# A change to a kernel

A Trainium2 kernel in raw Bass. Each change is traced through the code before it is run; then its result is given, and at the end why.

## The inputs

From the reference program:

~~~python
D_MODEL = 1024
BATCH = 1
SEQ = 1024
DEPTH = 1
DEC_BATCH = 8
DEC_SEQ = 1
PAST_LEN = 512
PAGE_SIZE = 128
D_MIX = D_MODEL
D_GROUP = D_MIX // 4
HEAD_DIM = D_GROUP // 4
H_FOX = D_GROUP // HEAD_DIM
H_NSA = D_GROUP // HEAD_DIM
G_NSA = 2
H_MEM = D_GROUP // HEAD_DIM
D_FOX = H_FOX * HEAD_DIM
D_NSA = H_NSA * HEAD_DIM
D_POOL = D_GROUP
D_MEMX = H_MEM * HEAD_DIM
KV_NSA = G_NSA * HEAD_DIM
POOL_WINDOWS = (2, 4, 8, 16)
N_POOL_GROUPS = len(POOL_WINDOWS)
POOL_GW = D_POOL // N_POOL_GROUPS
POOL_BUF = max(POOL_WINDOWS) - 1
N_MEM = 256
NSA_BLOCK = 64
NSA_TOPN = 16
NSA_WINDOW = 512
NSA_CMP_HID = 256
Q_BLOCK = 128
FGT_BIAS_MEAN = 3.0
RMS_EPS = 1e-6
NEG_INF = -1e30
FORCE_SCORE = 1e4
D_IN = 3 * D_FOX + H_FOX + D_NSA + 6 * KV_NSA + 3 * H_NSA + D_POOL + D_MEMX + D_MIX
kernel_name = "hymba_fox_nsa_pool_decoder_step"
F32 = jnp.float32
_drawn_inputs = setup_inputs
def setup_inputs(seed: int = 0) -> dict:
    key = jax.random.key(seed)
    k = jax.random.split(key, 24)
    n_pages = PAST_LEN // PAGE_SIZE
    n_used = DEC_BATCH * n_pages
    n_phys = n_used + max(1, n_used // 4)
    w_buf = min(NSA_WINDOW, PAST_LEN)
    def nrm(kk, shape, s=1.0):
        return s * jax.random.normal(kk, shape, F32)
    return {
        "x_prompt": nrm(k[0], (BATCH, SEQ, D_MODEL)),
        "x_sample": nrm(k[1], (DEC_BATCH, DEC_SEQ, D_MODEL)),
        "cache_fox_kv": nrm(k[2], (DEPTH, n_phys, PAGE_SIZE, 2, H_FOX, HEAD_DIM)),
        "cache_fox_lf": jax.nn.log_sigmoid(FGT_BIAS_MEAN + nrm(k[3], (DEPTH, n_phys, PAGE_SIZE, H_FOX))),
        "cache_nsa_kv": nrm(k[4], (DEPTH, n_phys, PAGE_SIZE, 4, G_NSA, HEAD_DIM)),
        "state_nsa_win": nrm(k[5], (DEPTH, DEC_BATCH, w_buf, 2, G_NSA, HEAD_DIM)),
        "state_pool": nrm(k[6], (DEPTH, DEC_BATCH, POOL_BUF, D_POOL)),
        "cache_mem_kv": nrm(k[7], (DEPTH, DEC_BATCH, N_MEM, 2, H_MEM, HEAD_DIM)),
        "page_table": jax.random.permutation(k[8], n_phys)[:n_used].reshape(DEC_BATCH, n_pages).astype(jnp.int32),
        "mem_prompt": nrm(k[9], (BATCH, N_MEM, D_MODEL)),
        "norm_g": 1.0 + nrm(k[10], (DEPTH, D_MODEL), 0.05),
        "w_in": nrm(k[11], (DEPTH, D_MODEL, D_IN), D_MODEL ** -0.5),
        "b_fgt": FGT_BIAS_MEAN + nrm(k[12], (DEPTH, H_FOX), 0.5),
        "nsa_pe": nrm(k[13], (DEPTH, 2, NSA_BLOCK, HEAD_DIM), 0.1),
        "nsa_w1": nrm(k[14], (DEPTH, 2, NSA_BLOCK * HEAD_DIM, NSA_CMP_HID), (NSA_BLOCK * HEAD_DIM) ** -0.5),
        "nsa_w2": nrm(k[15], (DEPTH, 2, NSA_CMP_HID, HEAD_DIM), (NSA_CMP_HID / 2.0) ** -0.5),
        "pool_w": nrm(k[16], (DEPTH, N_POOL_GROUPS, POOL_GW, POOL_GW), POOL_GW ** -0.5),
        "pool_scale": 1.0 + nrm(k[17], (DEPTH, D_POOL), 0.1),
        "w_mem_kv": nrm(k[18], (DEPTH, D_MODEL, 2 * D_MEMX), D_MODEL ** -0.5),
        "w_out": nrm(k[19], (DEPTH, D_MIX, D_MODEL), D_MIX ** -0.5),
        "final_g": 1.0 + nrm(k[20], (D_MODEL,), 0.05),
    }
def setup_inputs(seed=0):
    import zlib
    import numpy as np
    out = dict(_drawn_inputs(seed))
    spreads = {}
    factors = {'cache_fox_lf': 4.847, 'nsa_pe': 4.883}
    for name, (base, spread) in spreads.items():
        noise = np.random.default_rng([zlib.crc32(name.encode()), seed]).standard_normal(out[name].shape)
        drawn = base * np.exp(spread * noise) if base else spread * noise
        out[name] = jnp.asarray(drawn.astype(out[name].dtype))
    for name, factor in factors.items():
        out[name] = (out[name] * factor).astype(out[name].dtype)
    return out
~~~

## The kernel

This version passes the check below. Parts that the changes do not touch are left out, as marked.

~~~python
from contextlib import ExitStack
import concourse.bass as bass
from concourse import mybir
F32 = mybir.dt.float32
F32R = mybir.dt.float32r
BF16 = mybir.dt.bfloat16
I32 = mybir.dt.int32
ALU = mybir.AluOpType
ACT = mybir.ActivationFunctionType
AX = mybir.AxisListType
P = 128
D = 1024
KC = D // P
T = 1024
NB = 8
TT = T + NB
NQ = T // P
H = 4
DH = 64
# ... lines 20 to 22 left out
PAST = 512
NPG = PAST // P
NMEM = 256
WIN_T = 512 // P
CH = TT // 3
BLK = 64
NCB = T // BLK
SCB = PAST // BLK
SLOPES = [2.0 ** (-8.0 * (h + 1) / H) for h in range(H)]
POOLW = (2, 4, 8, 16)
R_PROMPT = 2 * NCB
R_ALL = R_PROMPT + 2 * NB * SCB
NJ = BLK // 2
C_FOXQ, C_FOXK, C_FOXV, C_F = 0, 256, 512, 768
# ... lines 37 to 42 stand in the diff
         ("ks", 0, C_NSAKV + 256), ("vs", 0, C_NSAKV + 384), ("kw", 0, C_NSAKV + 512), ("vw", 0, C_NSAKV + 640),
         ("pool", 0, C_POOL), ("pool", 1, C_POOL + 128)]
# ... lines 45 to 51 stand in the diff
QNI = {"foxq": 0, "nsaq": 4, "memq": 8}
O_SLOT = [0, 2, 3, 1]
def attention_units():
# ... lines 55 to 57 left out
    win = [("win", h, i, max(0, i - WIN_T), min(i, WIN_T) + 1) for i in range(NQ) for h in range(H)]
    both = [u for a, b in zip(sel, win) for u in (a, b)]
    return mem, fox, both
MEM_U, FOX_U, NSA_U = attention_units()
UNITS = MEM_U + FOX_U + NSA_U
G0 = [0]
for _u in UNITS:
    G0.append(G0[-1] + (_u[4] + 3) // 4)
# ... lines 66 to 84 stand in the diff
    return (g + 1) // 2
def odd(g):
    return g // 2
def build(nc, x_p, x_s, c_fox, c_lf, c_nsa, st_win, st_pool, c_mem, ptab, mem_p, norm_g, w_in, b_f, pe_, w1,
# ... lines 89 to 91 left out
    with ExitStack() as ctx:
        def sb(name, shape, dt=F32):
            return ctx.enter_context(nc.sbuf_tensor(name, shape, dt))
# ... lines 95 to 102 stand in the diff
        AUG = sb("AUG", [P, 8, TT])
        XT = sb("XT", [P, TT])
        NAT = sb("NAT", [P, NQ * 512])
        VW = sb("VW", [P, NQ * P])
        KW = sb("KW", [P, 4 * P])
        PP = sb("PP", [P, 4 * 1024])
        OB = sb("OB", [P, 4096 + NJ * (R_ALL + 1)])
        ident = sb("ident", [P, P])
        identb = sb("identb", [P, P], BF16)
        m_diag = sb("m_diag", [P, P], BF16)
# ... lines 113 to 120 stand in the diff
        stat = sb("stat", [P, 16])
        rms = sb("rms", [P, 32])
# ... lines 123 to 132 left out
        PLW = sb("PLW", [P, 2, DH])
        PLT = sb("PLT", [P, 2, NB])
        rcnt = sb("rcnt", [P, 2, 16])
        peb = sb("peb", [P, 2])
        cs = sb("cs", [P, 96])
        onesc = sb("onesc", [P, 1])
        SLC = sb("SLC", [P, 1])
        BC = sb("BC", [P, SCB])
        GC = sb("GC", [P, 2])
        E8 = sb("E8", [P, NB])
# ... lines 143 to 151 stand in the diff
        wol = HL[:, 0:KC * D].rearrange("p (k t) -> p k t", k=KC)
        mth, mtl = hh[:, :, T - NMEM:T], hl[:, :, T - NMEM:T]
        TH = WH[:, :, :, :].rearrange("p s k c -> p (s k c)")
# ... lines 155 to 159 left out
        FT = OB[:, 4096:4096 + NJ * (R_ALL + 1)].rearrange("p (j r) -> p j r", j=NJ)
        xr = OB[:, 0:4096].rearrange("p (s c) -> p s c", s=4)
        xn = OB[:, 4096:6144].rearrange("p (s c) -> p s c", s=2)
        gbc = OB[:, 6144:7168]
        pair = VW[:, :].rearrange("p (s a c) -> p s a c", s=4, a=2)
        w1s = PP[:, :].rearrange("p (s j e) -> p s j e", s=2, j=8)
        HS = KW[:, 0:2 * R_ALL].rearrange("p (a r) -> p a r", a=2)
        PS = ctx.enter_context(nc.psum_tensor("PS", [P, 8, 512], F32))
        def bk(i):
            return PS[:, i, :]
# ... lines 170 to 178 left out
        def xt_pairs(par, g):
            return XT[g * DH:(g + 1) * DH, 0:T].rearrange("p (n j r) -> p r n j", n=NCB, r=2)[:, par]
        def nat_place(what, j):
            return {"memk": (nat, P * j), "memv": (nat, 256 + P * j), "foxk": (nat, P * j),
# ... lines 183 to 195 stand in the diff
        s_gb = sem("s_gb")
        s_std = sem("s_std")
        s_sq = sem("s_sq")
        s_xn = sem("s_xn")
        s_itT = sem("s_itT")
        s_hi = sem("s_hi")
        s_lo = sem("s_lo")
        s_w = [sem(f"s_w{i}") for i in range(2)]
        s_wcp = sem("s_wcp")
        s_split = sem("s_split")
        s_proj = sem("s_proj")
        s_eva = sem("s_eva")
        s_evd = sem("s_evd")
        s_TA = sem("s_TA")
        s_TD = sem("s_TD")
        s_fA = sem("s_fA")
        s_fD = sem("s_fD")
# ... lines 213 to 219 left out
        s_on = sem("s_on")
        s_cst = sem("s_cst")
        s_pc = sem("s_pc")
# ... lines 223 to 252 left out
        s_ys = sem("s_ys")
        s_yo = sem("s_yo")
# ... lines 255 to 261 stand in the diff
        s_psum = sem("s_psum")
        s_psd = sem("s_psd")
# ... lines 264 to 289 left out
        X = OB[:, OT0:OT0 + PAST + 1]
# ... lines 291 to 295 left out
        mark = {}
        @block.tensor
        def _(pe):
# ... lines 299 to 327 left out
            def passes(out, lhs, rhs, k):
                mm(out, lhs[0], rhs[0], start=(k == 0), stop=False)
                mm(out, lhs[0], rhs[1], start=False, stop=False)
                return mm(out, lhs[1], rhs[0], start=False, stop=(k == KC - 1))
# ... lines 332 to 349 left out
            def taken(m):
                pe.wait_ge(s_eva, m + 1)
                pe.wait_ge(s_evd, DVE_TAKES[m + 1])
# ... lines 353 to 435 left out
            def pair_job(n, kind):
# ... lines 437 to 443 left out
                last.then_inc(s_TA if n % 2 == 0 else s_TD, 1)
                mark["pair", kind, n] = (s_TA, nA[0]) if n % 2 == 0 else (s_TD, nD[0])
            def compress(kind):
                out = job_d()
                tr(out[:, 0:NJ], pes[:, kind, :], ident[64:96, 64:96]).then_inc(s_TD, 1)
# ... lines 449 to 451 left out
                for c in range(4):
                    n = 4 * kind + c
                    pe.wait_ge(s_w1[n % 2], 16 * (n // 2 + 1))
                    for jj in range(8):
                        j = 8 * c + jj
                        for e in range(2):
                            last = mm(bk(e)[:, 0:R_ALL + 1], w1s[:, n % 2, jj, e * P:(e + 1) * P], FT[:, j, :],
                                      start=(j == 0), stop=(j == NJ - 1))
                    last.then_inc(s_w1u, 1)
            def compress_out(kind):
                pe.wait_ge(s_hs, kind + 1)
# ... lines 463 to 472 left out
                else:
# ... lines 474 to 479 left out
                    for g in range(2):
                        c0 = R_PROMPT + g * NB * SCB
                        for a in range(2):
                            last = mm(out[0:NB * SCB, 256 + g * DH:256 + (g + 1) * DH], HS[:, a, c0:c0 + NB * SCB],
# ... lines 484 to 496 stand in the diff
                for half in range(2):
                    out = job_d()
                    for t in range(4):
                        last = tr(out[0:H, t * P:(t + 1) * P], lf[:, 4 * half + t, :], ident[:, :])
                    last.then_inc(s_TD, 1)
# ... lines 502 to 508 stand in the diff
                        last = mm(out[:, (4 * i + h) * NCB:(4 * i + h + 1) * NCB],
                                  AUG[0:DH + 2, h, i * P:(i + 1) * P], KCa[:, h // 2, :], start=True, stop=True)
                last.then_inc(s_TD, 1)
            def cmp_turn():
                pe.wait_ge(s_cm, 1)
                for half in range(2):
# ... lines 515 to 517 left out
                    last.then_inc(s_TA if half == 0 else s_TD, 1)
            def cmp_out():
                jobs_taken()
                for q in range(4):
                    out = job_a() if q % 2 == 0 else job_d()
                    for a in range(2):
                        i = 2 * q + a
                        last = mm(out[:, a * 256:(a + 1) * 256], PP[:, 2048 + i * P:2048 + (i + 1) * P],
# ... lines 526 to 532 stand in the diff
                pe.wait_ge(s_pd, j + 1)
                for half in range(2):
                    for a in range(2):
# ... lines 536 to 540 left out
                        last.then_inc(s_TA if a == 0 else s_TD, 1)
# ... lines 542 to 551 left out
            JOBS = [("A", 0, [(pg, 0) for pg in range(4)]), ("D", 0, [(pg, 1) for pg in range(4)]),
# ... lines 553 to 674 left out
            for step, n in STEPS:
                if step == "item":
                    if n == 0:
                        pe.wait_ge(s_pc, 1)
# ... lines 679 to 685 left out
                elif step == "natural":
                    natural(n)
                elif step == "pair":
# ... lines 689 to 702 stand in the diff
                elif step == "forget":
                    forget_t()
                elif step == "compress":
# ... lines 706 to 727 left out
        def _(act):
            act1 = nc.scalar.activation
            nA, own = [0], [0]
            def link(ins):
                own[0] += 1
                ins.then_inc(s_a, 1)
                act.wait_ge(s_a, own[0])
# ... lines 735 to 738 left out
            def done(ins):
                ins.then_inc(s_fA, 1)
            def copy(out, in_, scale=None):
                if scale is None:
                    return act1(out, in_, ACT.Copy)
                return act1(out, in_, ACT.Copy, scale=scale)
            def square(i):
# ... lines 746 to 756 stand in the diff
            def hi(i):
                rows = NB if i == 10 else P
                act.wait_ge(s_itT, i + 1)
                src = PS[:, 2 * (i % 2):2 * (i % 2) + 2, :].rearrange("p a (k t) -> p (a k) t", k=4)[:, :, 0:rows]
                dst = mth[:, :, i * P:(i + 1) * P] if i < 2 else hh[:, :, (i - 2) * P:(i - 2) * P + rows]
                copy(dst, src).then_inc(s_hi, 1)
            def take(m):
                what, j, _ = TILES[m]
                s = m % 2
                act.wait_ge(s_proj, m + 1)
# ... lines 767 to 773 stand in the diff
                elif what == "memv":
                    if j:
                        act.wait_ge(s_TA, 3)
                        act.wait_ge(s_TD, 3)
                    copy(XT[0:DH, 0:NMEM], bk(4 + s)[0:DH, 0:NMEM]).then_inc(s_eva, 1)
                elif what in QNI:
                    copy(QNs[:, QNI[what] + 2 * j, :], news, SCALE)
                    copy(cut(AUG[0:DH, 2 * j, :]), src, SCALE).then_inc(s_eva, 1)
# ... lines 782 to 799 left out
            def attend(u0, u1):
                for u in [u0, u0 + 1] + list(range(u0 + 2, u1 + 2)):
                    if u < u1:
# ... lines 803 to 807 left out
                        act1(PP[:, (u % 2) * 1024:(u % 2) * 1024 + nk * P], flat(s0, nk), ACT.Exp,
                             bias=stat[:, u % 4:u % 4 + 1], accum_out=stat[:, 4 + u % 4:5 + u % 4]).then_inc(s_P, 1)
                    v = u - 1
                    if u0 <= v < u1:
                        for g in range(G0[v], G0[v + 1]):
                            if g % 2:
# ... lines 814 to 819 left out
                                copy(PP[:, o:o + n * P], bk(5)[:, 0:n * P]).then_inc(s_cA, 1)
# ... lines 821 to 828 stand in the diff
            const(PLW[:, :, :], pool_w[0].rearrange("(j a) c e -> (a c) j e", a=2))
            for a in range(2):
                const(PLS[a * DH:(a + 1) * DH, :, :],
# ... lines 832 to 842 stand in the diff
                    natural(n)
                elif step == "pair" and n % 2 == 0:
# ... lines 845 to 850 left out
                elif step == "gates":
                    act.wait_ge(s_fgv, 1)
                    act1(fga[:, :, 0:H], fga[:, :, 0:H], ACT.Exp, scale=-1.0)
                    act1(fga[:, :, H:16], FG[:, :, H:16], ACT.Exp, scale=-1.0).then_inc(s_fga, 1)
                    act.wait_ge(s_fga, 1)
                    act1(fga[:, :, 0:H], fga[:, :, 0:H], ACT.Ln, bias=1.0).then_inc(s_fga, 1)
                elif step == "compress":
                    act.wait_ge(s_eva, AT["vc" if n else "kc", 0] + 1)
                    if n:
                        act.wait_ge(s_w1u, 4)
                    for par in range(2):
                        last = copy(ft_prompt(par, 0), xt_pairs(par, 0))
                    last.then_inc(s_fta, 1)
                    act.wait_ge(s_w1u, 4 * (n + 1))
                    for a in range(2):
                        link(copy(peb[:, a:a + 1], bk(a)[:, R_ALL:R_ALL + 1]))
                    for a in range(2):
                        last = act1(HS[:, a, :], bk(a)[:, 0:R_ALL], ACT.Silu, bias=peb[:, a:a + 1])
                    last.then_inc(s_hs, 1)
                    if n == 0:
                        out = job()
                        copy(KCa[0:DH, :, :], out[0:DH, 0:R_PROMPT].rearrange("p (g n) -> p g n", g=2))
                        done(copy(KCs[:, :], out[:, 64:64 + NB * SCB]))
                elif step == "cmp_scores":
                    act.wait_ge(s_cmv, 1)
                    act1(PP[:, 0:512], PP[:, 0:512], ACT.Exp).then_inc(s_cma, 1)
# ... lines 877 to 935 left out
        def _(dve):
            v = nc.vector
            nD, own = [0], [0]
            def link(ins):
                own[0] += 1
                ins.then_inc(s_v, 1)
                dve.wait_ge(s_v, own[0])
# ... lines 943 to 946 left out
            def done(ins):
                ins.then_inc(s_fD, 1)
            def normalise(i):
                j = i - 2
                rows = NB if i == 10 else P
                dve.wait_ge(s_std, j + 1)
                dve.wait_ge(s_x[i % 4], 16 * (i // 4 + 1))
                if j == 0:
                    dve.wait_ge(s_gb, 16)
                if j >= 2:
                    dve.wait_ge(s_itT, i - 1)
                link(v.reciprocal(rms[0:rows, 16 + j:17 + j], rms[0:rows, 16 + j:17 + j]))
                v.scalar_tensor_tensor(out=xn[0:rows, j % 2, :], in0=xr[0:rows, i % 4, :],
                                       scalar=rms[0:rows, 16 + j:17 + j], in1=gbc[0:rows, :],
                                       op0=ALU.mult, op1=ALU.mult).then_inc(s_xn, 1)
            def lo(i):
# ... lines 963 to 967 left out
                else:
                    t = slice((i - 2) * P, (i - 2) * P + rows)
                    a, b = hh[:, :, t], hl[:, :, t]
# ... lines 971 to 977 stand in the diff
                src = PS[DH:P, 3 * s:3 * s + 3, 0:CH]
                news = PS[DH:P, 3 * s + 2, CH - NB:CH]
                cut = lambda ap: ap.rearrange("p (c t) -> p c t", c=3)
                if what == "memk":
                    last = v.tensor_copy(AUG[0:DH, 5 + 2 * j, 0:NMEM], bk(4 + s)[DH:P, 0:NMEM])
                elif what == "memv":
                    if j:
                        dve.wait_ge(s_TA, 3)
                        dve.wait_ge(s_TD, 3)
# ... lines 987 to 1031 left out
            def attend(u0, u1):
                negmax(u0)
                negmax(u0 + 1)
                for u in range(u0, u1):
                    for g in range(G0[u], G0[u + 1]):
                        if g % 2 == 0:
# ... lines 1038 to 1043 left out
                            v.tensor_copy(PP[:, o:o + n * P], bk(4)[:, 0:n * P]).then_inc(s_cD, 1)
                    if u > u0:
                        norm(u - 1)
                    if u + 2 < u1:
# ... lines 1048 to 1054 stand in the diff
                n = 15 + T
                def add(out, a, lo_, shift, rows=slice(0, P)):
# ... lines 1057 to 1066 left out
                for a, S_, w in parts:
# ... lines 1068 to 1070 left out
                    link(v.tensor_tensor(POOLD[r, j, 0:16], S_[r, 15:31], rcnt[r, j, :], ALU.mult))
                    last = v.tensor_tensor(POOLD[r, j, 0:16], POOLD[r, j, 0:16], U[r, 15:31], ALU.subtract)
# ... lines 1073 to 1097 stand in the diff
                    natural(n)
                elif step == "pair" and n % 2 == 1:
# ... lines 1100 to 1102 left out
                    done(v.tensor_copy(ft_cols(n % 8), out.rearrange("p (g n j) -> p g n j", g=2, n=8)))
                elif step == "attend":
# ... lines 1105 to 1112 stand in the diff
                    v.scalar_tensor_tensor(out=fga[:, :, 0:H], in0=lf[:, :, :], scalar=-1.0, in1=lf[:, :, :],
                                           op0=ALU.mult, op1=ALU.max).then_inc(s_fgv, 1)
                    dve.wait_ge(s_fga, 2)
                    v.scalar_tensor_tensor(out=lf[:, :, :], in0=lf[:, :, :], scalar=0.0, in1=fga[:, :, 0:H],
                                           op0=ALU.min, op1=ALU.subtract).then_inc(s_lf, 1)
                    link(v.tensor_scalar(fga[:, :, H:16], fga[:, :, H:16], 1.0, None, ALU.add))
                    v.reciprocal(fga[:, :, H:16], fga[:, :, H:16]).then_inc(s_gate, 1)
# ... lines 1120 to 1316 left out
        def _(pool):
            g = nc.gpsimd
            own = [0]
            def link(ins):
                own[0] += 1
                ins.then_inc(s_pb, 1)
                pool.wait_ge(s_pb, own[0])
            link(g.memset(ident[:, :], 0.0))
# ... lines 1325 to 1340 stand in the diff
                                 pattern=[[-1, P]], channel_multiplier=1))
            link(g.memset(m_win[:, :], 0.0))
# ... lines 1343 to 1365 left out
                        allow_small_or_imprecise_dtypes=True))
            link(g.memset(KCa[DH:DH + 2, :, :], 1.0))
# ... lines 1368 to 1391 stand in the diff
            win, wout = w_in[0], w_out[0]
            def load_x(i):
                src = mem_p[0, i * P:(i + 1) * P, :] if i < 2 else xs if i == 10 else xp[(i - 2) * P:(i - 1) * P, :]
                rows = NB if i == 10 else P
                if 4 <= i < 6:
                    sp.wait_ge(s_itT, i - 3)
                elif i >= 6:
                    sp.wait_ge(s_xn, i - 5)
                sp.dma_start(xr[0:rows, i % 4, :], src).then_inc(s_x[i % 4], 16)
            def load_w(m):
                if m >= 2:
                    sp.wait_ge(s_split, m - 1)
                if m >= NT:
                    src = wout[:, (m - NT) * P:(m - NT + 1) * P]
                else:
                    what, _, c = TILES[m]
                    src = (w_mem[0] if what in ("memk", "memv") else win)[:, c:c + P]
                sp.dma_start(WR[:, m % 2, :, :], src.rearrange("(k p) c -> p k c", p=P)).then_inc(s_w[m % 2], 16)
            def page(i):
                return sp.value_load(ptb[0:1, bass.ds(i, 1)], min_val=0, max_val=c_fox.shape[1] - 1)
            def load_pair(q):
                kind, n, half = q // 16, (q % 16) // 2, q % 2
                if q >= 4:
                    sem_, val = mark["pair", (q - 4) // 16, ((q - 4) % 16) // 2]
                    sp.wait_ge(sem_, val)
# ... lines 1417 to 1430 left out
            def jobs_done(step, n):
                a, d = mark[step, n]
                sp.wait_ge(s_fA, a)
                sp.wait_ge(s_fD, d)
# ... lines 1435 to 1439 left out
            for i, m in zip(range(4, 11), (2, 3, 4, 5, None, None, None)):
                load_x(i)
                if m is not None and m < 4:
                    load_w(m)
            load_w(4)
            load_w(5)
            sp.wait_ge(s_pt, 16)
            for q in range(4):
                load_pair(q)
            jobs_done("natural", 3)
            store_nat(o_memkv[0, 0].rearrange("(t p) a h d -> p t (a h d)", p=P), nat[:, 0:2, :])
            load_w(6)
            load_w(7)
            sp.wait_ge(s_lf, 1)
            sp.dma_start(o_lf[0, 0].rearrange("(t p) h -> p t h", p=P), lf[:, 0:NQ, :]).then_inc(s_st, 16)
            sp.dma_start(o_lf_s[0, :, 0, :], lf[0:NB, NQ, :]).then_inc(s_st, 16)
            load_w(8)
            sp.wait_ge(s_c, 1)
            sp.wait_ge(s_pc, 2)
            sp.dma_start(AUG[65:66, 0:4, 0:T], OB[0:H, 0:1024]).then_inc(s_aug, 16)
            sp.dma_start(AUG[64:65, 4:8, 0:T], OB[0:H, 1024:2048]).then_inc(s_aug, 16)
            for n in range(6):
                if n < 5:
# ... lines 1463 to 1469 stand in the diff
            load_w1(0)
            load_w1(1)
            load_w(14)
            load_w1(2)
            for q in range(16, 20):
                load_pair(q)
            load_w1(3)
            load_w1(4)
            load_w1(5)
            load_w(15)
            load_w(16)
            for q in range(20, 32):
                load_pair(q)
            load_w(17)
            load_w1(6)
            load_w1(7)
# ... lines 1486 to 1494 stand in the diff
            load_w(21)
            sp.wait_ge(s_on, len(UNITS))
            sp.wait_ge(s_nst, 80)
            for g, w in enumerate(POOLW):
                src = st_pool[0, :, 16 - w:15, g * DH:(g + 1) * DH]
                sp.dma_start(STP[g].rearrange("p (r c) -> p r c", c=DH), src).then_inc(s_stp, 16)
            load_w(22)
            sp.dma_start(o_pool_s[0, :, 0:14, :], st_pool[0, :, 1:15, :]).then_inc(s_st, 16)
            sp.dma_start(o_win_s[0, :, 0:511], st_win[0, :, 1:512]).then_inc(s_st, 16)
            for b in range(NB):
                for pg in range(NPG):
                    pn = page(NPG * b + pg)
                    sp.dma_start(LFP[pg * NB + b:pg * NB + b + 1, :],
                                 c_lf[0, bass.ds(pn, 1)].rearrange("o t h -> o (t h)")).then_inc(s_lfp, 16)
            load_w(23)
            jobs_done("pool_last", 1)
            sp.dma_start(o_pool[0, 0], poolp).then_inc(s_st, 16)
            for m in range(24, NT):
                load_w(m)
            def pages(b):
                return [page(b * NPG + pg) for pg in range(NPG)]
            def load_kv(b, br, kv, pn):
                if br in (0, 1):
                    for pg in range(NPG):
                        if br == 0:
                            dst = ring[:, 0, pg * 256:(pg + 1) * 256]
                            src = c_fox[0, bass.ds(pn[pg], 1), :, kv, :, :].rearrange("o t h d -> (o t) (h d)")
                        else:
                            dst = ring[:, 1, pg * P:(pg + 1) * P]
                            src = c_nsa[0, bass.ds(pn[pg], 1), :, 2 + kv, :, :].rearrange("o t g d -> (o t) (g d)")
                        sp.dma_start(dst, src).then_inc(s_kv[br], 16)
# ... lines 1526 to 1621 left out
~~~

## The check

Each version is built for the chip and then run in the instruction-level simulator with its race detector on. The run must end, and the outputs must be finite and agree with the reference within bounds. A version can fail by a data race, a semaphore race, a deadlock, NaN or inf, wrong values, a read of memory that it has not written, or a refusal by the build. The simulator fills memory that was never written with NaN and refuses most reads of bytes that still belong to an earlier tile.

## Change 1, to the kernel above

~~~diff
--- before.py
+++ after.py
@@ -37,6 +37,7 @@
 C_NSAQ, C_NSAKV, C_G, C_POOL, C_MEMQ, C_Z = 772, 1028, 1796, 1808, 2064, 2320
 TILES = [("memk", 0, 0), ("memk", 1, 128), ("memv", 0, 256), ("memv", 1, 384),
          ("memq", 0, C_MEMQ), ("memq", 1, C_MEMQ + 128),
+         ("gate", 0, C_F),
          ("foxq", 0, C_FOXQ), ("foxq", 1, C_FOXQ + 128), ("foxk", 0, C_FOXK), ("foxk", 1, C_FOXK + 128),
          ("foxv", 0, C_FOXV), ("foxv", 1, C_FOXV + 128),
          ("kc", 0, C_NSAKV), ("nsaq", 0, C_NSAQ), ("vc", 0, C_NSAKV + 128), ("nsaq", 1, C_NSAQ + 128),
@@ -45,7 +46,7 @@
 TILES += [("z", j, C_Z + 128 * j) for j in range(8)]
 NT = len(TILES)
 AT = {(w, j): m for m, (w, j, _) in enumerate(TILES)}
-DVE_TAKES = [sum(1 for w, _, _ in TILES[:m] if w != "z") for m in range(NT + 1)]
+DVE_TAKES = [sum(1 for w, _, _ in TILES[:m] if w not in ("z", "gate")) for m in range(NT + 1)]
 VSI = {("foxv", 0): 0, ("foxv", 1): 1, ("kc", 0): 2, ("vc", 0): 3, ("vs", 0): 4, ("vw", 0): 5,
        ("pool", 0): 6, ("pool", 1): 7}
 KNI = {"foxk": 0, "ks": 4, "kw": 6}
@@ -66,19 +67,19 @@
 STEPS = [("item", 0), ("item", 1), ("item", 2), ("item", 3), ("project", 0), ("item", 4),
          ("project", 1), ("natural", 0), ("item", 5), ("project", 2), ("natural", 1), ("item", 6),
          ("project", 3), ("natural", 2), ("item", 7), ("natural", 3), ("item", 8), ("item", 9), ("item", 10),
-         ("project", 4), ("project", 5), ("attend", 0),
-         ("gates", 0), ("project", 6), ("forget", 0), ("project", 7), ("pair", 0), ("project", 8), ("pair", 1),
-         ("project", 9), ("natural", 8), ("pair", 2), ("project", 10), ("natural", 9), ("pair", 3),
-         ("project", 11), ("natural", 10), ("pair", 4), ("natural", 11), ("pair", 5), ("pair", 6), ("pair", 7),
+         ("project", 4), ("project", 5), ("project", 6), ("attend", 0),
+         ("gates", 0), ("project", 7), ("forget", 0), ("project", 8), ("pair", 0), ("project", 9), ("pair", 1),
+         ("project", 10), ("natural", 9), ("pair", 2), ("project", 11), ("natural", 10), ("pair", 3),
+         ("project", 12), ("natural", 11), ("pair", 4), ("natural", 12), ("pair", 5), ("pair", 6), ("pair", 7),
          ("attend", 1),
-         ("project", 12), ("project", 13), ("natural", 12), ("compress", 0), ("project", 14), ("project", 15),
-         ("natural", 14)] + [("pair", 8 + n) for n in range(8)] + [
-         ("compress", 1), ("project", 16), ("cmp_scores", 0), ("project", 17), ("natural", 16), ("project", 18),
-         ("natural", 17), ("cmp_turn", 0), ("project", 19), ("natural", 18), ("cmp_out", 0), ("natural", 19),
+         ("project", 13), ("project", 14), ("natural", 13), ("compress", 0), ("project", 15), ("project", 16),
+         ("natural", 15)] + [("pair", 8 + n) for n in range(8)] + [
+         ("compress", 1), ("project", 17), ("cmp_scores", 0), ("project", 18), ("natural", 17), ("project", 19),
+         ("natural", 18), ("cmp_turn", 0), ("project", 20), ("natural", 19), ("cmp_out", 0), ("natural", 20),
          ("attend", 2),
-         ("project", 20), ("pool_last", 0), ("project", 21), ("pool_last", 1), ("project", 22), ("project", 23),
-         ("pool_map", 0), ("project", 24), ("project", 25), ("pool_map", 1)] + [
-         ("project", m) for m in range(26, 30)] + [
+         ("project", 21), ("pool_last", 0), ("project", 22), ("pool_last", 1), ("project", 23), ("project", 24),
+         ("pool_map", 0), ("project", 25), ("project", 26), ("pool_map", 1)] + [
+         ("project", m) for m in range(27, 31)] + [
          ("sample_new", 0), ("sample_keys", 0), ("sample_values", 0), ("mix", 0)]
 PHASE = [(0, len(MEM_U)), (len(MEM_U), len(MEM_U) + len(FOX_U)), (len(MEM_U) + len(FOX_U), len(UNITS))]
 def even(g):
@@ -95,8 +96,8 @@
         def sem(name):
             return ctx.enter_context(nc.semaphore(name))
         ctx.enter_context(nc.allow_non_contiguous_dma(reason="small strided rows"))
-        HH = sb("HH", [P, KC * TT + P - NB], F32R)
-        HL = sb("HL", [P, KC * TT + P - NB], F32R)
+        HH = sb("HH", [P, KC * TT], F32R)
+        HL = sb("HL", [P, KC * TT], F32R)
         WR = sb("WR", [P, 2, KC, P])
         WH = sb("WH", [P, 2, KC, P], F32R)
         WL = sb("WL", [P, 2, KC, P], F32R)
@@ -113,8 +114,6 @@
         m_win = sb("m_win", [P, P], BF16)
         m_cmp = sb("m_cmp", [P, NQ, NCB], BF16)
         seen0 = sb("seen0", [P, NCB])
-        FGH = sb("FGH", [P, KC, 16], F32R)
-        FGL = sb("FGL", [P, KC, 16], F32R)
         lf = sb("lf", [P, NQ + 1, H])
         fga = sb("fga", [P, NQ + 1, 16])
         bfb = sb("bfb", [P, H])
@@ -143,9 +142,8 @@
         XC = cs
         ptb = sb("ptb", [1, NB * NPG], I32)
         oTs = VS
-        FGW = XT[:, 256:384].rearrange("p (k c) -> p k c", k=KC)
-        PLS = XT[:, 384:512].rearrange("p (j c) -> p j c", j=2)
-        FG = XT[:, 512:512 + (NQ + 1) * 16].rearrange("p (t c) -> p t c", t=NQ + 1)
+        PLS = OB[:, 7168:7296].rearrange("p (j c) -> p j c", j=2)
+        FG = OB[:, 2048:2048 + (NQ + 1) * 16].rearrange("p (t c) -> p t c", t=NQ + 1)
         hh = HH[:, 0:KC * TT].rearrange("p (k t) -> p k t", k=KC)
         hl = HL[:, 0:KC * TT].rearrange("p (k t) -> p k t", k=KC)
         woh = HH[:, 0:KC * D].rearrange("p (k t) -> p k t", k=KC)
@@ -183,13 +181,13 @@
                     "foxv": (nat, 256 + P * j), "kc": (nat, 0), "vc": (nat, P), "ks": (nat, 256),
                     "vs": (nat, 384), "kw": (kw, 0), "vw": (vw, 0)}[what]
         def nat_free(eng, m):
-            if m == 8:
+            if m == 9:
                 eng.wait_ge(s_nst, 16)
-            if m == 12:
+            if m == 13:
                 eng.wait_ge(s_nst, 32)
         def xt_free(eng, m):
-            if m == 11:
-                a, d = mark["natural", 10]
+            if m == 12:
+                a, d = mark["natural", 11]
                 eng.wait_ge(s_TA, a)
                 eng.wait_ge(s_TD, d)
         s_x = [sem(f"s_x{i}") for i in range(4)]
@@ -255,7 +253,7 @@
         s_yst = [sem(f"s_yst{i}") for i in range(2)]
         s_xf = [sem(f"s_xf{i}") for i in range(2)]
         s_pt = sem("s_pt")
-        s_fgw = sem("s_fgw")
+        s_wg = sem("s_wg")
         s_lf = sem("s_lf")
         s_gate = sem("s_gate")
         s_qz = sem("s_qz")
@@ -484,13 +482,11 @@
                                       W2[:, 1, a, :], start=(a == 0), stop=(a == 1))
                     last.then_inc(s_TD, 1)
             def gates():
+                taken(6)
                 out = job_d()
-                pe.wait_ge(s_fgw, 2)
                 for t in range(NQ + 1):
-                    for k in range(KC):
-                        sl = slice(k * TT + t * P, k * TT + t * P + P)
-                        last = passes(out[:, t * 16:(t + 1) * 16], (HH[:, sl], HL[:, sl]),
-                                      (FGH[:, k, :], FGL[:, k, :]), k)
+                    rows = NB if t == NQ else P
+                    last = tr(out[0:rows, t * 16:(t + 1) * 16], XT[0:16, t * P:t * P + rows], ident[0:16, 0:16])
                 last.then_inc(s_TD, 1)
             def forget_t():
                 pe.wait_ge(s_lf, 1)
@@ -502,7 +498,7 @@
             def cmp_scores():
                 pe.wait_ge(s_aug, 48)
                 jobs_taken()
-                taken(15)
+                taken(16)
                 out = job_d()
                 for i in range(NQ):
                     for h in range(H):
@@ -526,7 +522,7 @@
                                   PP[:, 3072:3072 + 256], start=True, stop=True)
                     last.then_inc(s_TA if q % 2 == 0 else s_TD, 1)
             def pool_last(j):
-                taken(20 + j)
+                taken(21 + j)
                 out = job_d()
                 tr(out[0:15, 0:P], PP[:, j * 1056 + T:j * 1056 + T + 15], ident[:, :]).then_inc(s_TD, 1)
             def pool_map(j):
@@ -689,14 +685,14 @@
                     pair_job(n % 8, n // 8)
                 elif step == "attend":
                     if n == 0:
-                        taken(5)
+                        taken(6)
                         attend(0, len(MEM_U))
                     elif n == 1:
-                        taken(11)
+                        taken(12)
                         pe.wait_ge(s_aug, 32)
                         attend(len(MEM_U), len(MEM_U) + len(FOX_U))
                     else:
-                        taken(19)
+                        taken(20)
                         attend(len(MEM_U) + len(FOX_U), len(UNITS))
                 elif step == "gates":
                     gates()
@@ -746,11 +742,9 @@
                 j = i - 2
                 rows = NB if i == 10 else P
                 act.wait_ge(s_x[i % 4], 16 * (i // 4 + 1))
-                if j >= 2:
-                    act.wait_ge(s_itT, i - 1)
                 if j == 0:
                     act.wait_ge(s_pc, 1)
-                act1(xn[0:rows, j % 2, :], xr[0:rows, i % 4, :], ACT.Square, accum_out=rms[0:rows, j:j + 1]).then_inc(s_sq, 1)
+                act1(NAT[0:rows, 3072:4096], xr[0:rows, i % 4, :], ACT.Square, accum_out=rms[0:rows, j:j + 1]).then_inc(s_sq, 1)
                 act.wait_ge(s_sq, j + 1)
                 act1(rms[0:rows, 16 + j:17 + j], rms[0:rows, j:j + 1], ACT.Sqrt, bias=epsc[0:rows, :],
                      scale=1.0 / D).then_inc(s_std, 1)
@@ -767,7 +761,9 @@
                 src = PS[0:DH, 3 * s:3 * s + 3, 0:CH]
                 news = PS[0:DH, 3 * s + 2, CH - NB:CH]
                 cut = lambda ap: ap.rearrange("p (c t) -> p c t", c=3)
-                if what == "z":
+                if what == "gate":
+                    copy(cut(XT[0:16, :]), PS[0:16, 3 * s:3 * s + 3, 0:CH]).then_inc(s_eva, 1)
+                elif what == "z":
                     act1(cut(AUG[:, j, :]), PS[:, 3 * s:3 * s + 3, 0:CH], ACT.Silu).then_inc(s_eva, 1)
                 elif what == "memk":
                     copy(AUG[0:DH, 4 + 2 * j, 0:NMEM], bk(4 + s)[0:DH, 0:NMEM]).then_inc(s_eva, 1)
@@ -821,8 +817,6 @@
             def const(dst, src):
                 act.dma_start(dst, src).then_inc(s_cst, 16)
             act.dma_start(gbc, norm_g.partition_broadcast(P)).then_inc(s_gb, 16)
-            const(FGW[:, :, 0:H], w_in[0, :, C_F:C_F + H].rearrange("(k p) c -> p k c", p=P))
-            const(FGW[:, :, H:16], w_in[0, :, C_G:C_G + 12].rearrange("(k p) c -> p k c", p=P))
             const(bfb[:, :], b_f.partition_broadcast(P))
             const(pes[:, :, :], pe_[0].rearrange("k (j r) d -> j k (r d)", r=2))
             const(W2[:, :, :, :], w2[0].rearrange("k (a p) d -> p k a d", p=P))
@@ -832,11 +826,9 @@
                       pool_s.rearrange("o (j a e) -> o a j e", a=2, e=DH)[:, a].partition_broadcast(DH))
             for step, n in STEPS:
                 if step == "item":
-                    if n == 0:
-                        square(2)
+                    if n < 9:
+                        square(n + 2)
                     hi(n)
-                    if 2 <= n + 1 <= 10 and n > 1:
-                        square(n + 1)
                 elif step == "project":
                     take(n)
                 elif step == "natural":
@@ -971,7 +963,7 @@
                 v.tensor_tensor(b, src, a.bitcast(F32), ALU.subtract).then_inc(s_lo, 1)
             def take(m):
                 what, j, _ = TILES[m]
-                if what == "z":
+                if what in ("z", "gate"):
                     return
                 s = m % 2
                 dve.wait_ge(s_proj, m + 1)
@@ -1048,7 +1040,7 @@
                         negmax(u + 2)
                 norm(u1 - 1)
             def pool_mean(j):
-                dve.wait_ge(s_eva, 21 + j)
+                dve.wait_ge(s_eva, 22 + j)
                 dve.wait_ge(s_nst, 80)
                 U = PP[:, j * 1056:j * 1056 + 15 + T]
                 A, B = NAT[:, 2048:2048 + 15 + T], PP[:, 2112:2112 + 15 + T]
@@ -1073,25 +1065,11 @@
                 last.then_inc(s_pd, 1)
             for step, n in STEPS:
                 if step == "item":
-                    if n == 0:
-                        dve.wait_ge(s_cst, 128)
-                        dve.wait_ge(s_pc, 1)
-                        link(v.tensor_copy(FGH[:, :, :], FGW[:, :, :]))
-                        v.tensor_tensor(FGL[:, :, :], FGW[:, :, :], FGH[:, :, :].bitcast(F32), ALU.subtract).then_inc(s_fgw, 2)
-                        link(v.tensor_tensor(XT[:, 0:P], XT[:, 0:P], ident[:, :], ALU.mult))
-                        link(v.tensor_reduce(SLC[:, :], XT[:, 0:P], AX.X, ALU.add))
-                        link(v.tensor_scalar(BC[:, :], BC[:, :], SLC[:, 0:1], None, ALU.mult))
-                        for g, w in enumerate(POOLW):
-                            r = slice((g % 2) * DH, (g % 2 + 1) * DH)
-                            link(v.tensor_scalar(rcnt[r, g // 2, :], rcnt[r, g // 2, :], float(w), None, ALU.min))
-                        link(v.reciprocal(rcnt[:, :, :], rcnt[:, :, :]))
-                        link(v.tensor_tensor(PLW[:, :, :], PLW[:, :, :], PLS[:, :, :], ALU.mult))
                     if n == 1:
                         normalise(2)
+                    if 2 <= n < 10:
+                        normalise(n + 1)
                     lo(n)
-                    if 1 <= n < 10:
-                        if n + 1 > 2:
-                            normalise(n + 1)
                 elif step == "project":
                     take(n)
                 elif step == "natural":
@@ -1105,8 +1083,19 @@
                     attend(*PHASE[n])
                 elif step == "gates":
                     dve.wait_ge(s_pc, 2)
+                    dve.wait_ge(s_cst, 96)
+                    link(v.tensor_tensor(PP[:, 0:P], PP[:, 0:P], ident[:, :], ALU.mult))
+                    link(v.tensor_reduce(SLC[:, :], PP[:, 0:P], AX.X, ALU.add))
+                    link(v.tensor_scalar(BC[:, :], BC[:, :], SLC[:, 0:1], None, ALU.mult))
+                    for g, w in enumerate(POOLW):
+                        r = slice((g % 2) * DH, (g % 2 + 1) * DH)
+                        link(v.tensor_scalar(rcnt[r, g // 2, :], rcnt[r, g // 2, :], float(w), None, ALU.min))
+                    link(v.reciprocal(rcnt[:, :, :], rcnt[:, :, :]))
+                    link(v.tensor_tensor(PLW[:, :, :], PLW[:, :, :], PLS[:, :, :], ALU.mult))
                     out = job()
-                    v.tensor_copy(FG[:, :, :], out[:, 0:16 * (NQ + 1)].rearrange("p (t c) -> p t c", c=16)).then_inc(s_fD, 1)
+                    v.tensor_copy(FG[:, 0:NQ, :], out[:, 0:16 * NQ].rearrange("p (t c) -> p t c", c=16))
+                    link(v.memset(FG[:, NQ, :], 0.0))
+                    done(v.tensor_copy(FG[0:NB, NQ, :], out[0:NB, 16 * NQ:16 * (NQ + 1)]))
                     dve.wait_ge(s_fD, nD[0])
                     link(v.tensor_tensor(lf[:, :, :], FG[:, :, 0:H],
                                          bfb[:, :].unsqueeze(1).to_broadcast([P, NQ + 1, H]), ALU.add))
@@ -1325,16 +1314,35 @@
             link(g.affine_select(out=ident[:, :], in_=ident[:, :], compare_op=ALU.not_equal, fill=1.0, base=0,
                                  pattern=[[-1, P]], channel_multiplier=1))
             g.memset(epsc[:, :], EPS)
-            g.memset(onesc[:, :], 1.0)
+            g.memset(onesc[:, :], 1.0).then_inc(s_pc, 1)
+            ones = onesc[:, 0:1].unsqueeze(2).to_broadcast([P, KC, P])
+            def split(s, landed, hi_, lo_, count):
+                pool.wait_ge(s_w[s], landed)
+                g.tensor_tensor(hi_, WR[:, s, :, :], ones, ALU.mult).then_inc(s_wcp, 1)
+                pool.wait_ge(s_wcp, count)
+                g.tensor_tensor(lo_, WR[:, s, :, :], hi_.bitcast(F32), ALU.subtract).then_inc(s_split, 1)
+                pool.wait_ge(s_split, count)
+            def split_pair(it):
+                for s in range(2):
+                    used, landed, count = it * 2 + (s - 1), it * 16 + 16, it * 2 + (s + 1)
+                    pool.wait_ge(s_proj, used)
+                    split(s, landed, WH[:, s, :, :], WL[:, s, :, :], count)
+            pool.wait_ge(s_pc, 1)
+            for s in range(2):
+                split(s, 16, WH[:, s, :, :], WL[:, s, :, :], s + 1)
+            with pool.Fori(1, 3) as it:
+                split_pair(it)
+            pool.wait_ge(s_wg, 16)
+            with pool.Fori(3, 4) as it:
+                split_pair(it)
+            pool.wait_ge(s_on, len(MEM_U))
             for h in range(H):
-                g.memset(XT[:, h:P:H], SLOPES[h])
+                g.memset(PP[:, h:P:H], SLOPES[h])
             g.iota(BC[:, :], pattern=[[BLK, SCB]], base=BLK - 1 - PAST, channel_multiplier=0,
                    allow_small_or_imprecise_dtypes=True)
             g.iota(rcnt[:, :, :], pattern=[[0, 2], [1, 16]], base=1, channel_multiplier=0,
                    allow_small_or_imprecise_dtypes=True)
             g.memset(GC[:, :], 1.0)
-            link(g.memset(HH[:, KC * TT:].bitcast(F32), 0.0))
-            g.memset(HL[:, KC * TT:].bitcast(F32), 0.0).then_inc(s_pc, 1)
             link(g.tensor_copy(identb[:, :], ident[:, :]))
             link(g.memset(m_diag[:, :], 0.0))
             link(g.affine_select(out=m_diag[:, :], in_=m_diag[:, :], compare_op=ALU.is_ge, fill=NEG, base=0,
@@ -1368,24 +1376,14 @@
             g.iota(KCa[DH:DH + 1, :, :], pattern=[[0, 2], [BLK, NCB]], base=BLK - 1, channel_multiplier=0,
                    allow_small_or_imprecise_dtypes=True).then_inc(s_pc, 1)
             pool.wait_ge(s_pc, 2)
-            ones = onesc[:, 0:1].unsqueeze(2).to_broadcast([P, KC, P])
-            def split(s, landed, hi_, lo_, count):
-                pool.wait_ge(s_w[s], landed)
-                g.tensor_tensor(hi_, WR[:, s, :, :], ones, ALU.mult).then_inc(s_wcp, 1)
-                pool.wait_ge(s_wcp, count)
-                g.tensor_tensor(lo_, WR[:, s, :, :], hi_.bitcast(F32), ALU.subtract).then_inc(s_split, 1)
-                pool.wait_ge(s_split, count)
-            for s in range(2):
-                split(s, 16, WH[:, s, :, :], WL[:, s, :, :], s + 1)
-            with pool.Fori(1, NT // 2) as it:
-                for s in range(2):
-                    used, landed, count = it * 2 + (s - 1), it * 16 + 16, it * 2 + (s + 1)
-                    pool.wait_ge(s_proj, used)
-                    split(s, landed, WH[:, s, :, :], WL[:, s, :, :], count)
+            with pool.Fori(4, NT // 2) as it:
+                split_pair(it)
+            pool.wait_ge(s_proj, NT - 2)
+            split(0, 16 * (NT // 2 + 1), WH[:, 0, :, :], WL[:, 0, :, :], NT)
             pool.wait_ge(s_proj, NT)
             for j in range(KC):
                 c = slice(j * P, (j + 1) * P)
-                split(j % 2, 16 * ((NT + j) // 2 + 1), woh[:, :, c], wol[:, :, c], NT + j + 1)
+                split((NT + j) % 2, 16 * ((NT + j) // 2 + 1), woh[:, :, c], wol[:, :, c], NT + j + 1)
         @block.sync
         def _(sp):
             xp, xs = x_p[0], x_s[:, 0, :]
@@ -1463,7 +1461,7 @@
                     load_w(9 + n)
                 for q in (2 * n + 4, 2 * n + 5):
                     load_pair(q)
-            jobs_done("natural", 11)
+            jobs_done("natural", 12)
             store_nat(o_foxkv[0, 0].rearrange("(t p) a h d -> p t (a h d)", p=P), nat)
             sp.wait_ge(s_on, PHASE[1][1])
             sp.dma_start(AUG[64:66, :, :], AUG[96:98, :, :]).then_inc(s_aug, 16)
@@ -1486,9 +1484,9 @@
             load_w(18)
             load_w(19)
             load_w(20)
-            jobs_done("natural", 17)
+            jobs_done("natural", 18)
             store_nat(o_nsakv[0, 0].rearrange("(t p) a g d -> p t (a g d)", p=P), nat)
-            jobs_done("natural", 19)
+            jobs_done("natural", 20)
             ow = o_nsawin[0, 0].rearrange("(t p) a g d -> p t a (g d)", p=P)
             store_nat(ow[:, :, 0, :], kw)
             store_nat(ow[:, :, 1, :], vw[:, 4:8, :])
~~~

### Trace

1. The diff, hunk by hunk.
   - TILES gains ("gate", 0, C_F) at index 6, so NT goes from 30 to 31. DVE_TAKES excludes "gate".
   - STEPS gains a project 6, and later tile numbers move up by one.
   - HH and HL lose their P - NB padding columns. FGH and FGL go. FGW goes, while PLS and FG move from XT into OB.
   - The numbers in nat_free and xt_free move up by one.
   - Semaphore s_fgw is replaced by s_wg.
   - PE gates() becomes transposes of XT[0:16]. The `taken` numbers shift.
   - ACT square writes NAT[:, 3072:4096] and loses an s_itT wait. take gets a "gate" branch. Two FGW const DMAs go. The square order changes.
   - DVE: take skips "gate", the pool_mean wait becomes 22 + j, constants move from item 0 to gates, and normalise precedes lo.
   - Pool: s_pc comes early, the weight splits are interleaved with constants, a new `pool.wait_ge(s_wg, 16)` appears, slopes go to PP, and the split tail handles an odd NT.
   - SP: only jobs_done indices change.

2. Early Pool code. `g.memset(onesc[:, :], 1.0).then_inc(s_pc, 1)` follows an unsignalled memset of epsc. Could ACT read epsc too soon? The Trainium skill says a core serves the same partitions of each instruction and goes on to N+1 after its share of N, and that completion needs all eight cores. So onesc done means each core had finished epsc. ident is linked before that. The wait on s_pc 1 in square(2) covers both.

3. Square order. ACT item n now does square(n+2), then hi(n). Could it block? n=0: square(2) needs load_x(2). n=2: square(4) needs load_x(4), which waits s_itT ≥ 1, set by the transposes of item 0. n=8: square(10) needs load_x(10), which waits s_xn ≥ 5, that is normalise(6), issued by DVE at item 5. No cycle. The scratch NAT[:, 3072:4096] is token group 6 and 7 of the eight 512-wide groups, while the memory store takes nat[:, 0:2], so the two do not meet. Each Square is followed by a wait on s_sq, so the next write to the scratch is ordered.

4. normalise before lo. At DVE item 2: normalise(3) has j=1 and waits s_std ≥ 2, from square(3) in ACT item 1. Item 9: normalise(10) has j=8, waits s_std ≥ 9 from square(10) in ACT item 8, and s_itT ≥ 9, the transposes of item 8. Those do not need lo(9). The xn slot j%2 was last read by item i-2, covered by s_itT ≥ i-1. This place closes.

5. Weight splits on Pool, by hand. s=0,1 outside a loop: waits s_w ≥ 16, counts 1 and 2 (tiles 0, 1). `pool.Fori(1, 3)`: it=1 gives used 1 and 2, landed 32, counts 3 and 4 (tiles 2, 3). it=2 gives used 3 and 4, landed 48, counts 5 and 6 (tiles 4, 5). Next comes `pool.wait_ge(s_wg, 16)`, then `pool.Fori(3, 4)`: it=3, used 5 and 6, landed 64, counts 7 and 8 (tiles 6, 7). So tile 6, the gate tile, is split only after s_wg reaches 16.

6. Who raises s_wg? The name is created by the diff: `-s_fgw = sem("s_fgw")` and `+s_wg = sem("s_wg")`. Any increment must therefore stand on an added line, because the old code had no such name. Added lines with then_inc name s_eva, s_sq, s_pc, s_wcp and s_split, and s_TD, s_fD and the links are touched besides; none names s_wg. In the ACT hunk the two FGW const DMAs are removed without a replacement. In the SP hunks only "natural" numbers change.

7. Could load_w carry the increment? It is printed in full and unchanged: `sp.dma_start(WR[:, m % 2, :, :], src.rearrange("(k p) c -> p k c", p=P)).then_inc(s_w[m % 2], 16)`. For m=6 it takes win[:, 768:896] and raises s_w[0]. Between jobs_done("natural", 3) and the s_lf wait SP has only the store, load_w(6) and load_w(7). The lines left out of the before version are unchanged and belong to a program without s_wg. The wait has no setter.

8. What stands still. Pool blocks after s_split = 6. load_w(6) waits s_split ≥ 5 and load_w(7) waits ≥ 6, so both are issued. Then `sp.wait_ge(s_lf, 1)` blocks SP, since lf comes from gates. PE project 6 needs WH and WL of tile 6, slot 0; the lines of its wait are left out, but even if it ran, Pool does not move on. The remaining Pool work includes `pool.wait_ge(s_on, len(MEM_U))`, the masks and the second s_pc, which DVE awaits at gates (`dve.wait_ge(s_pc, 2)`). s_pc stays at 1, so gates never runs, s_lf stays 0, and nothing finishes.

9. Does the gate tile hold the right data anyway? load_w(6) brings columns 768 to 895, of which only 768 to 771 are forget gates. The 12 NSA gates start at C_G = 1796. XT rows 4 to 15 would hold nsaq columns. A separate DMA into columns 4:16 of WR slot 0, signalled on s_wg, is what the wait seems to stand for, and no printed line issues it. Those values would be wrong, but the run stops before they could be used.

10. Remaining places, briefly. PLS in OB[7168:7296] lies past gbc (6144:7168) and inside OB, which has 4096 + 32·161 = 9248 columns. FG in OB[2048:2320] overlays xr slot 2, whose last reader, normalise(10), precedes gates on the DVE queue. The const count drops by 32, from 128 to 96, as two DMAs go. The split tail: NT=31, loop it=4..14 reaches count 30, then split(0, 256, …, 31) with 16 loads in slot 0. The counts agree. Removed HH padding: the sample transpose in gates uses rows NB only.

11. Forecast. The races examined close. The wait on s_wg fails on every schedule, because no instruction ever raises that semaphore, and Pool, DVE gates and SP then stay blocked. The wrong gate columns rank behind it. A hang is expected.

Verdict before the run: it deadlocks (chance of passing: 2 in 100).

### Result

The version deadlocked.

~~~text
DeadlockException: Deadlock detected!
simulate(): machine quiescent with 18 timeline(s) still parked — deadlock:
  The program has branches, so an instruction said to be still to come may never run.
  Core 0: PL is stuck at I-8905 (RegisterMove, just before k
~~~

## Trying a fix

Steps 5 to 7 found it. `PL` is Pool; its `RegisterMove`, `I-8905`, likely sets up `Fori(3, 4)` behind the unraised `s_wg` wait; the message is cut there. The repair must fetch the twelve `C_G` columns (step 9) and signal `s_wg`; SP, beside `load_w(6)`, fits.

~~~diff
--- before.py
+++ after.py
@@ -1448,4 +1448,6 @@
             store_nat(o_memkv[0, 0].rearrange("(t p) a h d -> p t (a h d)", p=P), nat[:, 0:2, :])
             load_w(6)
+            sp.wait_ge(s_w[0], 64)
+            sp.dma_start(WR[:, 0, :, 4:16], win[:, C_G:C_G + 12].rearrange("(k p) c -> p k c", p=P)).then_inc(s_wg, 16)
             load_w(7)
             sp.wait_ge(s_lf, 1)
~~~

Tiles 0, 2, 4 and 6 bring `s_w[0]` to 64, so the overlay follows the full write of slot 0. Pool splits only after `s_wg` is 16, and `load_w(8)` waits for that split, so neither overlap races. Rows 4 to 15 become the gates. The risk is a fault hidden in left-out lines, such as a stale bank wait after the parity shift or a count of `s_cst`; the printed counts agree, so a pass is favoured. Chance of passing: 83 in 100.

The patched version gave wrong values.

~~~text
output 0 (1, 1024, 1024): relative error 7.061e-02 (under 2e-2 is asked for); farthest at (0, 114, 914): -0.582809567451477 for 0.7198730111122131
output 1 (8, 1, 1024): relative error 1.619e-06 (under 2e-2 is asked for); farthest at (2, 0, 1016): -2.6434268951416016 for -2.643436908721924
output 2 (1, 1, 1024, 2, 4, 64): relative error 2.347e-06 (under 2e-2 is asked for); farthest at (0, 0, 642, 0, 2, 20): -3.356485366821289 for -3.3565115928649902
output 3 (1, 1, 1024, 4): relative error 5.210e-06 (under 2e-2 is asked for); farthest at (0, 0, 136, 0): -0.39638811349868774 for -0.3963947892189026
output 4 (1, 1, 1024, 4, 2, 64): relative error 2.340e-06 (under 2e-2 is asked for); farthest at (0, 0, 446, 2, 0, 40): 4.097668647766113 for 4.097697734832764
[cut]
~~~

### A second try, on top of the first

The deadlock is gone, and the accurate output 3 and decode output 1 show that the `s_wg` load works. A hidden fault shows: output 0 is 7.061e-02 off, farthest at row 114; the report is cut after output 4. The change moved `FG` from `XT` to `OB[:, 2048:2320]`. Step 10 cleared that place against `xr` only. But `attend` 0 now runs before gates, and `O_SLOT = [0, 2, 3, 1]` suggests that memory results stay in the second 2048 columns of `OB`; the norm lines are left out, so this is likely, not shown. Copying the logits there would then spoil the first 272 columns without a race. `FG` needs space that is dead between `attend` 0 and forget. `OB[:, 0:272]` likely qualifies: the forget sums are written to `OB[0:H, 0:2048]` afterwards, which shows it for partitions `0:H` only. `PLS` at 7168 lies outside that slot.

~~~diff
--- before.py
+++ after.py
@@ -144,5 +144,5 @@
         oTs = VS
         PLS = OB[:, 7168:7296].rearrange("p (j c) -> p j c", j=2)
-        FG = OB[:, 2048:2048 + (NQ + 1) * 16].rearrange("p (t c) -> p t c", t=NQ + 1)
+        FG = OB[:, 0:(NQ + 1) * 16].rearrange("p (t c) -> p t c", t=NQ + 1)
         hh = HH[:, 0:KC * TT].rearrange("p (k t) -> p k t", k=KC)
         hl = HL[:, 0:KC * TT].rearrange("p (k t) -> p k t", k=KC)
~~~

The copy now lands on `xr` slot 0, whose last reader, `normalise(8)`, is earlier on the DVE queue. DVE waits for `s_fga` 2 before forget, so ACT has read `FG` before the sums overwrite it. Space and counts stay unchanged. Row 114 lies in the first 128 rows, which fits the overlay. The risk is that the memory results lie elsewhere or that the cut report holds another fault; a pass is still expected. Chance of passing: 87 in 100.

The patched version passed the check.

The passing run confirms that moving `FG` alone removes the wrong values; where memory results lie stayed a guess, and nothing was run on a chip. The patches cure both faults. The first holds `load_w(7)` until tile 6 has landed. `FG` has `(NQ + 1) * 16` = 144 columns, not 272, so it filled `OB[:, 2048:2192]`. The tries' "now runs before gates" is false: the old `STEPS` had that order. Output 3 holds the forget values from the columns that `load_w(6)` brings, so it does not test the twelve columns of the `s_wg` load; of the two outputs named in the second try, only output 1 can speak for them. The time of the forget writes rests on left-out lines.

## Why change 1 failed

The rule for the deadlock comes from the code: a `wait_ge` for a positive value, here 16, on a semaphore that nothing raises is never met. Before the change, `s_fgw` had a setter, the DVE subtraction in item 0 with `.then_inc(s_fgw, 2)`, and the gate columns came through the two `FGW` loads, which the change removed, without a replacement for the twelve columns at `C_G`. A chip would hang too, because nothing in the failing program raises `s_wg` there either.

The runs showed a second fault. Its rule is that a buffer may be overlaid only on bytes whose contents nobody reads afterwards. Ordering the new write after the old readers is not enough when another result has been stored there in the meantime. All the accesses may be ordered, so that no race is reported, and the values are still wrong. Before the change `FG` stood in `XT[:, 512:656]`, outside `OB`. That memory results occupied the new place is the likely reading of the runs, since the lines that store them are left out.

The trace in hindsight. The forecast of a deadlock was right. Steps 6 and 7 decided it, and the first run of the patched code went past the wait.

Step 10 is wrong about `FG`. It has 9 × 16 = 144 columns, so it took `OB[2048:2192]`, not OB[2048:2320]. The step also compared the place only with `xr`, and did not ask what `attend` 0 may have left in `OB` before gates. The wrong prompt output, gone once `FG` was moved, shows that the place was not free.

Recounted against the code, these hold: split counts 3 to 8 for it=1 to 3, landed 256 and count 31 in the tail, the const total of 96 and the `OB` width of 9248.

Step 9's second fault, columns 772 to 783 loaded in place of the 12 at `C_G`, is gone from the patched version, whose added DMA reads `C_G`. Its effect on values was not run.

To carry over. When a change replaces one semaphore by a new name and adds a wait on it, look for an instruction that increments that name, and check that the DMA which the wait stands for is issued. When it also moves a buffer into shared memory, recount its columns and check every result that is still to be read there, not only the view that was last seen in that place.
